# A change to a kernel

A Trainium2 kernel in raw Bass for eight cores. Each change is traced through the code before it is run; then its result is given, and at the end why.

## The inputs

From the reference program:

~~~python
D_MODEL = 1024
BATCH = 1
SEQ = 16384
DEPTH = 1
DEC_BATCH = 32
DEC_SEQ = 1
PAST_LEN = 16384
W_ATT = D_MODEL // 2
HD_ATT = 64
H_ATT = W_ATT // HD_ATT
DILATIONS = ((128, 1), (512, 4), (2048, 16))
MAX_WINDOW = max(w for w, _ in DILATIONS)
Q_BLOCK = 128
N_BUCKETS = 32
MAX_EXACT = N_BUCKETS // 2
BUCKET_MAX_DIST = MAX_WINDOW
W_RET = D_MODEL - W_ATT
H_RET = 4
DK_RET = W_RET // H_RET
DV_RET = W_RET // H_RET
RET_CHUNK = 128
ROPE_BASE = 10000.0
W_MIX = W_ATT + W_RET
D_FF = 4 * D_MODEL
SPLITS = (W_ATT, W_ATT, W_ATT, H_RET * DK_RET, H_RET * DK_RET, H_RET * DV_RET, H_RET * DV_RET)
D_IN = sum(SPLITS)
ALPHA = (2.0 * DEPTH) ** 0.25
BETA = (8.0 * DEPTH) ** -0.25
LN_EPS = 1e-5
GN_EPS = 1e-6
F32 = jnp.float32
def setup_inputs(seed: int = 0) -> dict:
    key = jax.random.key(seed)
    ks = jax.random.split(key, 16)
    nrm = jax.random.normal
    win_buf = min(MAX_WINDOW, PAST_LEN)
    col_scale = np.ones((D_IN,), np.float32)
    offs = np.cumsum((0,) + SPLITS)
    col_scale[offs[2]:offs[3]] = BETA
    col_scale[offs[5]:offs[6]] = BETA
    return {
        'x_prompt': nrm(ks[0], (BATCH, SEQ, D_MODEL), F32),
        'x_sample': nrm(ks[1], (DEC_BATCH, DEC_SEQ, D_MODEL), F32),
        'cache_kv_win': nrm(ks[2], (DEPTH, DEC_BATCH, win_buf, 2, H_ATT, HD_ATT), F32),
        'state_ret': 0.5 * nrm(ks[3], (DEPTH, DEC_BATCH, H_RET, DK_RET, DV_RET), F32),
        'w_in': nrm(ks[4], (DEPTH, D_MODEL, D_IN), F32) * D_MODEL ** -0.5 * jnp.asarray(col_scale),
        'rel_bias': 0.5 * nrm(ks[5], (N_BUCKETS, H_ATT), F32),
        'w_out': nrm(ks[6], (DEPTH, W_MIX, D_MODEL), F32) * W_MIX ** -0.5 * BETA,
        'ln1_g': 1.0 + 0.05 * nrm(ks[7], (DEPTH, D_MODEL), F32),
        'ln1_b': 0.02 * nrm(ks[8], (DEPTH, D_MODEL), F32),
        'w_up': nrm(ks[9], (DEPTH, D_MODEL, D_FF), F32) * D_MODEL ** -0.5,
        'w_down': nrm(ks[10], (DEPTH, D_FF, D_MODEL), F32) * D_FF ** -0.5 * BETA,
        'ln2_g': 1.0 + 0.05 * nrm(ks[11], (DEPTH, D_MODEL), F32),
        'ln2_b': 0.02 * nrm(ks[12], (DEPTH, D_MODEL), F32),
    }
~~~

## The kernel

This version passes the check below. Parts that the changes do not touch are left out, as marked.

~~~python
import math
import numpy as np
import concourse.bass as bass
import concourse.mybir as mybir
from concourse.bass_utils import run_bass_kernel_spmd
F32 = mybir.dt.float32
BF16 = mybir.dt.bfloat16
ALU = mybir.AluOpType
AF = mybir.ActivationFunctionType
AX = mybir.AxisListType
NCORES = 8
NHALO = 42
HJ = (6, 11, 21, 42)
T = 2048
ALPHA = 2.0 ** 0.25
# ... lines 16 to 19 left out
class Count:
    def __init__(self, sem):
        self.sem = sem
        self.n = 0
    def up(self, ins):
        self.n += 1
        ins.then_inc(self.sem, 1)
    def hold(self, e):
        e.wait_ge(self.sem, self.n)
# ... lines 29 to 41 left out
def first_plan():
# ... lines 43 to 64 left out
    samp_units = [("q", NHALO), ("k", NHALO), ("sv", NHALO), ("qr", NHALO), ("kr", NHALO), ("vr", NHALO), ("gate", NHALO)]
    own_units = [[(what, NHALO + 1 + i) for what in ("gate", "vr", "qr", "kr")] for i in range(16)]
    place, act_after, dve_after, bank, before = {}, {}, {}, {}, {}
    na = nd = 0
    last = {}
    for u in sum(halo_units, []) + sum(group_units, []) + samp_units + sum(own_units, []):
        place[u] = len(place)
        second = u[0] in ("qr", "kr", "vr", "gate") and u[1] > NHALO
        bank[u] = 4 + place[u] % 2 if second else 1 + place[u] % 4
        before[u] = last.get(bank[u])
        last[bank[u]] = u
        own_rows = (u[0] == "kT" and u[1] >= 4) or (u[0] == "v" and u[1] >= 16)
        na += u[0] in ("kT", "qT", "q", "v", "vr", "gate")
        nd += u[0] in ("qr", "kr", "k", "sv", "gate") or own_rows
# ... lines 79 to 81 left out
COL = {"q": 0, "qT": 0, "k": 1, "kT": 1, "v": 2, "sv": 2, "qr": 3, "kr": 4, "vr": 5, "gate": 6}
def build():
# ... lines 84 to 90 left out
    xo = din("xo", [T, 1024]).ap()
    xs = din("xs", [128, 1024]).ap()
# ... lines 93 to 118 left out
    y_p = dout("y_p", [T, 1024]).ap()
    y_s = dout("y_s", [4, 1024]).ap()
    kTp = dout("kTp", [512, T]).ap()
    vp = dout("vp", [T, 512]).ap()
# ... lines 123 to 126 left out
    OB = [dscr("OB%d" % i, [T, VROW], F32) for i in range(2)]
    OL = dscr("OL", [T + 128, 512], F32).ap()
    GS = dscr("GS", [T + 128, 512], BF16).ap()
    ATTt = dscr("ATT", [T + 128, 512], BF16)
# ... lines 131 to 141 left out
    def sem(name):
        return nc.alloc_semaphore(name=name)
# ... lines 144 to 174 left out
    KT = az.get(4 * 4096, BF16).rearrange("p (c t) -> p c t", c=4)
    QT = az.get(4 * 2048, BF16).rearrange("p (c r a) -> p c r a", c=4, r=4)
    EB = ay.get(3 * 8 * 256, BF16).rearrange("p (i h q) -> p i h q", i=3, h=8)
# ... lines 178 to 200 left out
    SLOT = [0, 2, 1, 3, 4, 6, 5, 7]
# ... lines 202 to 263 left out
    yacc = [ay.get(1024, F32) for _ in range(2)] + [az.get(1024, F32) for _ in range(5)]
    ln1g_sb, ln1b_sb, ln2g_sb, ln2b_sb = [az.get(1024, F32) for _ in range(4)]
# ... lines 266 to 268 left out
    ot2 = [az.get(512, F32) for _ in range(2)]
# ... lines 270 to 345 left out
    for p in range(NHALO):
# ... lines 347 to 349 left out
        if p in near_at:
            g, q = divmod(near_at.index(p), 4)
# ... lines 352 to 390 left out
    def sp_first(e):
        consts = [(vtab, c_vtab), (kdec, c_kdec), (identf, c_ident), (jflip, c_jflip), (delta, c_delta), (drow, c_drow)]
        def stored(u):
# ... lines 394 to 418 left out
            elif what == "gate":
                e.wait_ge(s_evd, dve_after[u])
                e.dma_start(out=GS[T:T + 128, :], in_=g_s).then_inc(s_sqw, 16)
        cs_in(e, 0)
        for dst, src in consts:
            e.dma_start(out=dst, in_=src).then_inc(s_const, 16)
# ... lines 425 to 553 left out
    def act_read(e, u):
# ... lines 555 to 557 left out
        src = ps[bank[u]]
        e.wait_ge(s_pj, place[u] + 1)
        if what == "kT":
            if u[1] >= 4:
                e.wait_ge(s_evd, dve_after[u])
            ins = e.activation(out=KT[:, u[2], u[1] * 512:(u[1] + 1) * 512], in_=src, func=AF.Copy)
        elif what == "qT":
            ins = e.activation(out=QT[:, u[2], :, (u[1] - 4) * 128:(u[1] - 3) * 128],
                               in_=src.rearrange("p (a r) -> p r a", r=4), func=AF.Copy, scale=0.125)
        elif what == "q":
            e.wait_ge(s_kTo[3], 16 * 4)
            ins = e.activation(out=sq_f, in_=src, func=AF.Copy, scale=0.125)
        elif what == "v":
# ... lines 571 to 576 left out
            ins = e.activation(out=va[:, :, 0:64], in_=src.rearrange("p (h d) -> p h d", h=8), func=AF.Copy)
        elif what == "vr" and u[1] == P_SAMP:
            e.wait_ge(s_kTo[2], 16 * 4)
            ins = e.activation(out=v_f, in_=src, func=AF.Copy)
        elif what == "vr":
# ... lines 582 to 584 left out
            ins = e.activation(out=v_bb[r % 3][:, c0:512], in_=src[:, c0:512], func=AF.Copy)
        else:
            if u[1] >= P_OWN + 1:
                e.wait_ge(s_evd, dve_after["gate", u[1] - 1])
            ins = e.activation(out=th_s if u[1] == P_SAMP else th, in_=src, func=AF.Tanh, scale=0.5)
# ... lines 590 to 596 left out
    def act_first(e, own):
        for what, x in first:
# ... lines 599 to 605 left out
            elif what == "flip":
                e.wait_ge(s_flip, x + 1)
                dst, src = EB[:, x // 8, SLOT[x % 8], :], ps[5][:, 0:256]
                if x < 8:
                    dst = dst.rearrange("p (k r a) -> p k r a", k=2, r=4)
                    src = src.rearrange("p (k a r) -> p k r a", k=2, r=4)
                e.activation(out=dst, in_=src, func=AF.Copy).then_inc(s_eba, 1)
        e.wait_ge(s_vm, 3)
        e.activation(out=mfin[0:1, 3:4], in_=mfin[0:1, 3:4], func=AF.Sqrt).then_inc(s_am, 1)
    def dve_read(e, u):
        what = u[0]
        src = ps[bank[u]]
        if what == "kT" and u[1] >= 4:
# ... lines 619 to 621 left out
            e.tensor_copy(out=k_f4[u[2]], in_=src).then_inc(s_evd, 1)
        elif what == "k":
            e.wait_ge(s_pj, place[u] + 1)
            e.wait_ge(s_kTo[0], 16 * 4)
            e.tensor_copy(out=k_f4[0], in_=src).then_inc(s_evd, 1)
        elif what == "v" and u[1] >= 16:
# ... lines 628 to 631 left out
            e.tensor_copy(out=v_f2[i % 2], in_=src).then_inc(s_evd, 1)
        elif what == "sv":
            e.wait_ge(s_pj, place[u] + 1)
            e.wait_ge(s_vpo[0], 16 * 8)
            e.tensor_copy(out=v_f2[0], in_=src).then_inc(s_evd, 1)
        elif what == "gate":
# ... lines 638 to 642 left out
            e.scalar_tensor_tensor(out=dst, in0=t, scalar=1.0, in1=src, op0=ALU.add, op1=ALU.mult).then_inc(s_evd, 1)
        elif what in ("qr", "kr"):
# ... lines 645 to 652 left out
            psv = src.rearrange("p (h two d) -> p h two d", h=4, two=2)
# ... lines 654 to 661 left out
    def dve_state(e, p):
# ... lines 663 to 670 left out
        for h in range(h0s[p], 4):
            hs = slice(h * 128, (h + 1) * 128)
            if kind == "own":
                ins = e.scalar_tensor_tensor(out=S_f[:, hs], in0=S_f[:, hs], scalar=float(GAM[h] ** 128),
                                             in1=ps[b][:, hs], op0=ALU.mult, op1=ALU.add)
            else:
                ins = e.scalar_tensor_tensor(out=S_f[:, hs], in0=ps[b][:, hs],
                                             scalar=float(GAM[h] ** (128 * (NHALO - 1 - idx))),
                                             in1=S_f[:, hs], op0=ALU.mult, op1=ALU.add)
        ins.then_inc(s_S, 1)
    def dve_first(e, own):
# ... lines 682 to 684 left out
        own.hold(e)
# ... lines 686 to 703 left out
        own.up(e.tensor_reduce(out=mfin[0:8, 0:1], in_=mxn[0:8, 5:12:2], axis=AX.X, op=ALU.max))
        own.up(e.tensor_reduce(out=mfin[0:8, 1:2], in_=mxn[0:8, 4:12:2], axis=AX.X, op=ALU.max))
        own.up(e.tensor_reduce(out=mfin[0:8, 2:3], in_=mxn[0:8, 0:4], axis=AX.X, op=ALU.max))
        own.hold(e)
# ... lines 708 to 711 left out
        own.up(e.tensor_copy(out=mfin[0:1, 5:7], in_=ps[7][0:1, 0:2]))
        own.hold(e)
# ... lines 714 to 717 left out
        own.up(e.tensor_copy(out=negm, in_=ps[6][:, 0:1]))
    def pool_combine(e, u):
# ... lines 720 to 727 left out
        elif what in ("qr", "kr"):
# ... lines 729 to 739 left out
            e.tensor_tensor(out=dv[:, h0:4, 1, :], in0=rv[2], in1=rv[3], op=ALU.add).then_inc(s_rot, 1)
# ... lines 741 to 747 left out
    def pool_first(e, own):
# ... lines 749 to 761 left out
        def squares(u):
            what, g = u
            for c in range(4):
# ... lines 765 to 769 left out
                if what == "kT":
                    src = KT[:, c, g * 512:(g + 1) * 512]
                else:
                    src = QT[:, c, :, (g - 4) * 128:(g - 3) * 128]
                    dst = dst.rearrange("p (r a) -> p r a", r=4)
                e.tensor_tensor(out=dst, in0=src, in1=src, op=ALU.mult).then_inc(s_sqd, 1)
# ... lines 776 to 788 left out
        for what, x in first:
# ... lines 790 to 801 left out
            elif what == "taps":
# ... lines 803 to 807 left out
                for i, dil in enumerate(DILS):
                    src = bass.AP(cache, (b * 2048 + 2048 - 128 * dil) * 1024, [[dil * 1024, 128], [1, 1024]])
                    e.dma_start(out=taps[3 * b + i], in_=src).then_inc(s_taps, 16)
# ... lines 811 to 841 left out
    def sp_sample(e):
        e.wait_ge(s_oret, 1)
        e.dma_start(out=OL[T:T + 128, :], in_=oret_s).then_inc(s_out, 16)
# ... lines 845 to 851 left out
        e.dma_start(out=ATT[T:T + 128, :], in_=att_ns).then_inc(s_out, 16)
        e.wait_ge(s_out, 80)
    def pool_sample(e):
        e.tensor_scalar(out=krot_f, in0=krot_f, scalar1=float(128.0 ** -0.5), scalar2=None, op0=ALU.mult).then_inc(s_krs, 1)
    def dve_sample(e, own):
# ... lines 857 to 871 left out
        for b in range(4):
            for i in range(3):
                k = 3 * b + i
                own.up(e.tensor_tensor(out=prod2[k % 2], in0=taps[k][:, 0:512], in1=qbc[:, b, :], op=ALU.mult))
                own.hold(e)
                e.tensor_reduce(out=Lall[:, i, b * 8:(b + 1) * 8], in_=prod2[k % 2].rearrange("p (h d) -> p h d", h=8),
                                axis=AX.X, op=ALU.add).then_inc(s_lg, 1)
        e.wait_ge(s_qkv32, 48)
        e.wait_ge(s_bs, 1)
        own.up(e.tensor_tensor(out=prod1[S32, :], in0=k32[S32, :], in1=q32[S32, :], op=ALU.mult))
        own.hold(e)
        own.up(e.tensor_reduce(out=sm[S32, 0:1], in_=prod1[S32, :], axis=AX.X, op=ALU.add))
        own.hold(e)
        own.up(e.tensor_scalar(out=Lg[S32, 128:387:129], in0=bs_sb[S32, 128:387:129], scalar1=sm[S32, 0:1], scalar2=None,
                               op0=ALU.add))
        e.wait_ge(s_ltr, 1)
        for i in range(3):
            ts = slice(i * 129, i * 129 + 128)
            own.up(e.tensor_tensor(out=Lg[S32, ts], in0=bs_sb[S32, ts], in1=ps[1][0:32, i * 128:(i + 1) * 128], op=ALU.add))
        own.hold(e)
        own.up(e.tensor_reduce(out=sm[S32, 1:2], in_=Lg[S32], axis=AX.X, op=ALU.max))
        own.hold(e)
        e.tensor_scalar(out=sm[S32, 2:3], in0=sm[S32, 1:2], scalar1=-1.0, scalar2=None, op0=ALU.mult).then_inc(s_mx, 1)
        e.wait_ge(s_krs, 1)
        own.up(e.tensor_tensor(out=prod4[0:4, :], in0=qrot_f[0:4, :], in1=krot_f[0:4, :], op=ALU.mult))
        own.hold(e)
        own.up(e.tensor_reduce(out=qk[0:4, :], in_=prod4[0:4, :].rearrange("p (h d) -> p h d", h=4), axis=AX.X, op=ALU.add))
        own.hold(e)
        own.up(e.tensor_tensor(out=oin[0:4, :].rearrange("p (h d) -> p h d", h=4),
                               in0=v_f[0:4, :].rearrange("p (h d) -> p h d", h=4),
                               in1=qk[0:4, :].unsqueeze(2).broadcast_to([4, 4, 128]), op=ALU.mult))
        e.wait_ge(s_scr, 1)
        e.wait_ge(s_sin, 32)
        own.up(e.tensor_tensor(out=oret_s[0:4, :], in0=ps[3][0:4, :], in1=gam[0:4, :], op=ALU.mult))
        own.hold(e)
        e.tensor_tensor(out=oret_s[0:4, :], in0=oret_s[0:4, :], in1=oin[0:4, :], op=ALU.add).then_inc(s_oret, 1)
        e.wait_ge(s_pp, 1)
        own.up(e.tensor_tensor(out=sm[S32, 4:5], in0=Pp[S32, 128:129], in1=Pp[S32, 257:258], op=ALU.add))
        own.hold(e)
        own.up(e.tensor_tensor(out=sm[S32, 4:5], in0=sm[S32, 4:5], in1=Pp[S32, 386:387], op=ALU.add))
        own.up(e.reciprocal(out=sm[S32, 5:6], in_=sm[S32, 3:4]))
        own.hold(e)
        e.wait_ge(s_ptr, 2)
        for b in range(4):
            hs = slice(b * 8, (b + 1) * 8)
            src = ps[2][:, 0:96].rearrange("p (i m) -> p i m", i=3)[:, :, hs]
            own.up(e.tensor_copy(out=pz_hi[:, :, b, hs], in_=src))
            own.hold(e)
            e.tensor_tensor(out=pz_lo[:, :, b, hs], in0=src, in1=pz_hi[:, :, b, hs], op=ALU.subtract).then_inc(s_pz, 1)
        for b in range(4):
            e.wait_ge(s_skv, b + 1)
            for h in range(4):
                hs = slice(h * 128, (h + 1) * 128)
                ins = e.scalar_tensor_tensor(out=st[:, b * 4 + h, :], in0=st[:, b * 4 + h, :], scalar=float(GAM[h]),
                                             in1=ps[4 + b][:, hs], op0=ALU.mult, op1=ALU.add)
            ins.then_inc(s_snew, 1)
        e.wait_ge(s_spv, 1)
        own.up(e.tensor_tensor(out=prod4[S32, :], in0=ps[0][0:32, :], in1=hmask[S32, :], op=ALU.mult))
        own.hold(e)
        own.up(e.tensor_reduce(out=o32[S32], in_=prod4[S32, :].rearrange("p (h d) -> p d h", h=8), axis=AX.X, op=ALU.add))
        own.hold(e)
        own.up(e.scalar_tensor_tensor(out=o32[S32], in0=v32[S32, :], scalar=sm[S32, 4:5], in1=o32[S32], op0=ALU.mult, op1=ALU.add))
        own.hold(e)
# ... lines 935 to 1021 left out
    def sp_second(e):
# ... lines 1023 to 1056 left out
        for H in range(NH + 1):
            i, r = divmod(H, R)
# ... lines 1059 to 1067 left out
            if r == 2 and own(i):
                e.wait_ge(s_evd, dve_after["gate", P_OWN + i])
# ... lines 1070 to 1078 left out
    def pe_second(e):
# ... lines 1080 to 1143 left out
        for H in range(NH + 1):
            i, r = divmod(H, R)
            if H < NH:
                score(*divmod(H, 2))
# ... lines 1148 to 1150 left out
            if H:
                value(*divmod(H - 1, 2))
# ... lines 1153 to 1160 left out
    def act_second(e):
# ... lines 1162 to 1178 left out
        for H in range(NH):
            i, r = divmod(H, R)
            exps(*divmod(H, 2))
            if r == 0 and own(i - 2):
                out_copy(i - 2)
            if r == 1 and own(i):
                act_read(e, ("gate", P_OWN + i))
# ... lines 1186 to 1191 left out
    def dve_second(e):
        def out(b):
# ... lines 1194 to 1199 left out
                    e.wait_ge(s_obw[b % 2], ob_stored(b // 2))
                e.tensor_copy(out=dst, in_=o).then_inc(s_od, 1)
            else:
                m = b - 32
                e.wait_ge(s_obs, m + 1)
                if m < 2:
                    e.wait_ge(s_obw[b % 2], ob_stored(16))
                else:
                    e.wait_ge(s_at1, m - 1)
                e.tensor_tensor(out=dst, in0=ob_in[m % 2][0].rearrange("p (two x) -> p two x", two=2), in1=o,
                                op=ALU.add).then_inc(s_od, 1)
                e.wait_ge(s_od, b + 1)
                e.reciprocal(out=rden[m % 2], in_=ob_st[b % 2].rearrange("p (h d) -> p h d", h=8)[:, :, 64]).then_inc(s_rd, 1)
        def weights(b, half):
            hsl = slice(half * 1024, (half + 1) * 1024)
            e.wait_ge(s_exp, 2 * b + half + 1)
            if b >= 2:
                e.wait_ge(s_pv, 2 * (b - 2) + half + 1)
            e.tensor_tensor(out=PTm[b % 2][:, hsl], in0=Pexp[b % 2][:, hsl],
                            in1=EB[:, blocks[b][0], half * 4:(half + 1) * 4, :].rearrange("p h q -> p (h q)"),
                            op=ALU.mult).then_inc(s_ptm, 1)
        def q_decayed(i):
            e.wait_ge(s_kqT, i + 1)
            if i >= 2:
                e.wait_ge(s_ro, i - 1)
            if i == 0:
                e.wait_ge(s_const2, 32)
            e.tensor_tensor(out=gT2[i % 2][:, 0:512], in0=kqT[:, 0:512], in1=qdec, op=ALU.mult).then_inc(s_qd, 1)
        def scores_decayed(i):
            e.wait_ge(s_sc, i + 1)
            if i:
                e.wait_ge(s_ro, i)
            e.tensor_tensor(out=sT_b, in0=ps[7], in1=dmt, op=ALU.mult).then_inc(s_sT, 1)
        for H in range(NH + 1):
            i, r = divmod(H, R)
            if r == 0 and own(i - 1):
                dve_read(e, ("kr", P_OWN + i - 1))
            if r == 2 and own(i):
                dve_read(e, ("gate", P_OWN + i))
            if r == 2 and own(i - 2):
                dve_state(e, P_OWN + i - 2)
            if r == 3 and own(i - 1):
                q_decayed(i - 1)
            if r == 4 and own(i - 1):
                scores_decayed(i - 1)
            if H < NH:
                weights(*divmod(H, 2))
            if r == 3 and own(i):
                dve_read(e, ("qr", P_OWN + i))
            if H % 2 == 0 and H:
                out(H // 2 - 1)
    def pool_second(e):
        def load_x(i):
            if i >= 3:
                e.wait_ge(s_pj, place["kr", P_OWN + i - 3] + 1)
            e.dma_start(out=xown[i % 3].rearrange("p c t -> p (c t)"), in_=xt[NHALO + i]).then_inc(s_xo[i % 3], 16)
        load_x(0)
        load_x(1)
        for H in range(NH + 1):
            i, r = divmod(H, R)
            if r == 0 and own(i):
                if i + 2 < 16:
                    load_x(i + 2)
                if 2 <= i < 10:
                    c = i - 2
                    e.dma_start(out=w_out_sb[:, c, :], in_=w_out[c * 128:(c + 1) * 128, :]).then_inc(s_wo, 16)
            if r == 0 and own(i - 1):
                pool_combine(e, ("kr", P_OWN + i - 1))
            if r == 4 and own(i):
                pool_combine(e, ("qr", P_OWN + i))
            if H >= 64 and H % 2 == 0 and H < NH:
                m = H // 2 - 32
                e.wait_ge(s_obi[m % 2], 32 * (m // 2 + 1))
                e.tensor_tensor(out=ob_in[m % 2][0], in0=ob_in[m % 2][0], in1=ob_in[m % 2][1], op=ALU.add).then_inc(s_obs, 1)
            if H >= 66 and H % 2 == 0:
                n = H // 2 - 33
                e.wait_ge(s_rd, n + 1)
                if n >= 2:
                    e.wait_ge(s_attw[n % 2], 16 * (n // 2))
                e.tensor_tensor(out=att_st[n % 2].rearrange("p (h d) -> p h d", h=8),
# ... lines 1280 to 1285 stand in the diff
    s_ot, s_at, s_xf = s_attw, s_olw, s_obw + s_obi
    OT0, AT0, XF0 = 128, 128, (ob_stored(16), ob_stored(16), 256, 256)
    s_gt = [sem("gate_in%d" % i) for i in range(2)]
    s_gvar = sem("group_var")
    s_gsd = sem("group_sd")
    s_gn = sem("group_normed")
    s_yrb = sem("gated")
    s_ytr = sem("gated_transposed")
    s_yT = sem("gated_T_copied")
    s_mix = sem("mixed")
    s_rr = sem("residual_summed")
# ... lines 1297 to 1302 stand in the diff
    s_up = sem("up_projected")
    s_ups = sem("sample_up_projected")
    s_rel = sem("relu_done")
    s_rels = sem("sample_relu_done")
    s_hT = sem("squared")
    s_hTs = sem("sample_squared")
    s_dn = sem("down_projected")
    s_dns = sem("sample_down_projected")
    s_yad = sem("y_added")
    s_yads = sem("sample_y_added")
    s_nrm = sem("y_normed")
    s_aff = sem("y_affine")
    s_y = [sem("y_stored%d" % i) for i in range(7)]
    def bank_use(g, kind, k):
        return g * 40 + (k if kind == "up" else 32 + k)
    def bank_freed(e, use):
        if use < 4:
            return
        g, k = divmod(use - 4, 40)
        if k < 32:
            e.wait_ge(s_rel, g * 32 + k + 1)
# ... lines 1324 to 1356 stand in the diff
        for dst, src in ((ln1g_sb, ln1g), (ln1b_sb, ln1b), (ln2g_sb, ln2g), (ln2b_sb, ln2b)):
            e.dma_start(out=dst, in_=bass.AP(src, 0, [[0, 128], [1, 1024]])).then_inc(s_lnp, 16)
        tile_in(2)
        x_in(2)
        for q in range(3, 7):
            tile_in(q)
            if q < 6:
                x_in(q)
        for g in range(4):
            for t in range(4):
                if 7 + 4 * g + t < NQ:
                    tile_in(7 + 4 * g + t)
                if 6 + 4 * g + t < NQ:
                    x_in(6 + 4 * g + t)
        for i in range(7):
            e.wait_ge(s_y[i], 16 * len([q for q in range(NQ) if q % 7 == i]))
    def pe_output(e):
        def gated(q):
            e.wait_ge(s_yrb, q + 1)
            if q:
                e.wait_ge(s_yT, q)
            e.wait_ge(s_at[q % 2], AT0 + 16 * (q // 2 + 1))
            for c in range(4):
                e.transpose(psb[6][:, c * 128:(c + 1) * 128], att_t2[q % 2][:, c * 128:(c + 1) * 128], identb)
            for h in range(4):
                ins = e.transpose(psb[6][:, 512 + h * 128:640 + h * 128], yrb2[q % 2][:, h * 128:(h + 1) * 128], identb)
# ... lines 1383 to 1390 stand in the diff
                if q >= 2:
                    e.wait_ge(s_rr, 2 * (q - 2) + half + 1)
                if q >= 5:
                    e.wait_ge(s_rr, 2 * (q - 1) + half + 1)
                for c in range(8):
                    ins = e.matmul(ps[b], lhsT=gT2[q % 2][:, c * 128:(c + 1) * 128], rhs=w_out_sb[:, c, nsl],
                                   start=c == 0, stop=c == 7)
                ins.then_inc(s_mix, 1)
        def x1_transposes(q):
            e.wait_ge(s_x1b, q + 1)
            if q:
# ... lines 1402 to 1414 stand in the diff
                    e.wait_ge(s_wup[rk % 4], 16 * (rk // 4 + 1))
                use = bank_use(g, "up", k)
                bank_freed(e, use)
                if use == 0:
                    e.wait_ge(s_rr, 8)
# ... lines 1420 to 1437 stand in the diff
                ins.then_inc(s_dns, 1)
        def down(rd):
            g, t = divmod(rd, 4)
            e.wait_ge(s_hT, 32 * (g + 1))
            for half in range(2):
                use = bank_use(g, "down", 2 * t + half)
                bank_freed(e, use)
                for c in range(32):
                    ins = e.matmul(ps[use % 4], lhsT=hT[:, c, t * 128:(t + 1) * 128],
                                   rhs=wdn[:, c, half * 512:(half + 1) * 512], start=c == 0, stop=c == 31)
# ... lines 1448 to 1473 stand in the diff
            e.wait_ge(s_gvar, q + 1)
            e.activation(out=gst[:, 32:36], in_=gst[:, 32:36], func=AF.Sqrt).then_inc(s_gsd, 1)
        def gated_T(q):
            e.wait_ge(s_ytr, q + 1)
            if q >= 2:
                e.wait_ge(s_mix, 2 * (q - 1))
            e.activation(out=gT2[q % 2], in_=psb[6], func=AF.Copy).then_inc(s_yT, 1)
        def ln_sd(which, q):
            k = ln_no[which, q]
            e.wait_ge(s_var, k + 1)
            e.activation(out=stats[:, 14:15], in_=stats[:, 14:15], func=AF.Sqrt).then_inc(s_sd, 1)
        def x1_bf16(q):
            e.wait_ge(s_ln, q + 1)
            if q:
                e.wait_ge(s_x1t, q)
# ... lines 1489 to 1507 stand in the diff
                e.wait_ge(s_up, hk + 1)
# ... lines 1509 to 1550 stand in the diff
                own.up(e.bn_stats(out=gst[:, h * 6:h * 6 + 6], in_=o[:, h * 128:(h + 1) * 128]))
            own.hold(e)
            for h in range(4):
# ... lines 1554 to 1559 stand in the diff
            own.up(e.scalar_tensor_tensor(out=gst[:, 36:40], in0=gst[:, 24:32:2], scalar=-1.0, in1=gst[:, 32:36],
                                          op0=ALU.mult, op1=ALU.mult))
            own.hold(e)
            for h in range(4):
                hs = slice(h * 128, (h + 1) * 128)
# ... lines 1565 to 1571 stand in the diff
            own.hold(e)
# ... lines 1573 to 1578 stand in the diff
            own.up(e.scalar_tensor_tensor(out=stats[:, 15:16], in0=stats[:, 12:13], scalar=-1.0, in1=stats[:, 14:15],
                                          op0=ALU.mult, op1=ALU.mult))
            own.hold(e)
            return e.tensor_scalar(out=src, in0=src, scalar1=stats[:, 14:15], scalar2=stats[:, 15:16], op0=ALU.mult, op1=ALU.add)
        def ln1(q):
            e.wait_ge(s_xf[q % 4], XF0[q % 4] + 16 * (q // 4 + 1))
            for half in range(2):
                nsl = slice(half * 512, (half + 1) * 512)
                e.wait_ge(s_mix, 2 * q + half + 1)
# ... lines 1588 to 1610 stand in the diff
                e.wait_ge(s_dn, n)
# ... lines 1612 to 1638 stand in the diff
            e.wait_ge(s_gn, q + 1)
            e.wait_ge(s_gt[sl], 16 * (q // 2 + 1))
            if q >= 2:
                e.wait_ge(s_ytr, q - 1)
            e.tensor_tensor(out=yrb2[sl], in0=ot2[sl], in1=gt2[sl], op=ALU.mult).then_inc(s_yrb, 1)
        def up(g):
            for k in range(32):
                hk = 32 * g + k
                e.wait_ge(s_rel, hk + 1)
                if g:
                    e.wait_ge(s_dn, 8 * g)
# ... lines 1650 to 1683 stand in the diff
            sp_first(e)
            barrier(e, 1)
            sp_sample_loads(e)
            sp_sample(e)
            barrier(e, 2)
            sp_second(e)
            barrier(e, 3)
            sp_output(e)
        @block.tensor
        def _(e):
            pe_first(e)
            barrier(e, 1)
            pe_sample(e)
            barrier(e, 2)
            pe_second(e)
            barrier(e, 3)
            pe_output(e)
        @block.scalar
        def _(e):
            own = Count(c_act)
            act_first(e, own)
            barrier(e, 1)
            act_sample(e)
            barrier(e, 2)
            act_second(e)
            barrier(e, 3)
            act_output(e)
        @block.vector
        def _(e):
            own = Count(c_dve)
            dve_first(e, own)
            barrier(e, 1)
            dve_sample(e, own)
            barrier(e, 2)
            dve_second(e)
            barrier(e, 3)
            dve_output(e, own)
        @block.gpsimd
        def _(e):
            own = Count(c_pool)
            pool_first(e, own)
            barrier(e, 1)
            pool_sample(e)
            barrier(e, 2)
            pool_second(e)
            barrier(e, 3)
            pool_output(e, own)
    return nc
def _t5_bucket(dist):
    dist = np.asarray(dist)
    d_f = np.maximum(dist, 1).astype(np.float32)
    large = 16 + (np.log(d_f / np.float32(16)) / np.float32(math.log(2048 / 16)) * np.float32(16)).astype(np.int32)
    large = np.minimum(large, 31)
    return np.where(dist < 16, dist, large)
def _constants(core):
    c = {}
    c["c_ident"] = np.eye(128, dtype=np.float32)
    c["c_jflip"] = np.ascontiguousarray(np.eye(128, dtype=np.float32)[::-1])
    half = 64
    inv_freq = (np.float32(1.0) / (np.float32(10000.0) ** np.linspace(0.0, 1.0, half, dtype=np.float32))).astype(np.float32)
    cs = np.zeros((NHALO + 17, 128, 2, 64), np.float32)
    for ti in range(NHALO + 17):
        if ti < NHALO + 16:
            pos = (core * T - NHALO * 128 + ti * 128 + np.arange(128)).astype(np.float32)
        else:
            pos = np.full(128, 16384, np.float32)
        ang = (pos[:, None] * inv_freq[None, :]).astype(np.float32)
        cs[ti, :, 0, :] = np.cos(ang)
        cs[ti, :, 1, :] = np.sin(ang)
    c["c_cs"] = cs.reshape((NHALO + 17) * 128, 128)
    vt = np.ones((128, 33), np.float32)
    if core == 0:
        vt[:, 0:16] = 0.0
    c["c_vtab"] = vt
    lg = np.log(np.array(GAM, np.float64))
    kk = np.arange(128)[:, None]
    qq = np.arange(128)[None, :]
    dmt = np.zeros((128, 4, 128), np.float64)
    qdec = np.zeros((128, 4, 128), np.float64)
    kdec = np.zeros((128, 4, 128), np.float64)
# ... lines 1764 to 1805 left out
def kernel(x_prompt, x_sample, cache_kv_win, state_ret, w_in, rel_bias, w_out,
# ... lines 1807 to 1814 left out
    for c in range(NCORES):
        m = {}
        m["xo"] = xp[c * T:(c + 1) * T]
        xh_ = np.zeros((NHALO * 128, 1024), np.float32)
        lo = c * T - NHALO * 128
        if c > 0:
            xh_[max(0, -lo):] = xp[max(lo, 0):c * T]
        xs = np.zeros((128, 1024), np.float32)
        xs[0:4] = x_sample[c * 4:(c + 1) * 4, 0]
        m["xs"] = xs
        rows = np.concatenate([xh_, m["xo"], xs], axis=0)
# ... lines 1826 to 1841 left out
    y_prompt = np.concatenate([R[c]["y_p"] for c in range(NCORES)], axis=0)[None]
    y_sample = np.concatenate([R[c]["y_s"] for c in range(NCORES)], axis=0)[:, None, :]
    kv_win_prompt = np.stack([R[7]["kTp"].T.reshape(2048, 8, 64), R[7]["vp"].reshape(2048, 8, 64)], axis=1)[None, None]
# ... lines 1845 to 1850 left out
~~~

## The check

Each version is built for the chip and then run in the instruction-level simulator with its race detector on. The run must end, and the outputs must be finite and agree with the reference within bounds. A version can fail by a data race, a semaphore race, a deadlock, NaN or inf, wrong values, a read of memory that it has not written, or a refusal by the build. The simulator fills memory that was never written with NaN and refuses most reads of bytes that still belong to an earlier tile. The race detector takes semaphore waits and drains, with what follows from them, as order. Queue order serves between TensorE's matmuls and transposes, except in the row-tile case below; on another engine it does not order a compute instruction's write after an earlier compute instruction's read, whatever the distance. It also counts as data races, when nothing orders them, two engines on one PSUM bank and 32-partition quadrant, reads included; two matmuls from different row tiles of one tiling mode into one bank and quadrant; and two Pool instructions in which different Q7 cores both read or both write the same 16 partitions, the cores being counted from each operand's start partition. A wait on an engine's compute instruction covers its earlier compute instructions. Most reads of SBUF or PSUM bytes last written under another tensor's name are refused, padding included.

## Change 1, to the kernel above

~~~diff
--- before.py
+++ after.py
@@ -1280,6 +1280,11 @@
                                 in0=ob_st[n % 2].rearrange("p (h d) -> p h d", h=8)[:, :, 0:64],
                                 in1=rden[n % 2].unsqueeze(2).broadcast_to([128, 8, 64]), op=ALU.mult).then_inc(s_at1, 1)
     NQ = 17
+    SMP = 16
+    def brought(rd):
+        return [4 + rd] if rd < 11 else [15, SMP] if rd == 11 else []
+    def finished(q):
+        return q + 1 if q < 12 else 13 if q == SMP else q + 2
     s_wd = sem("w_down_in")
     s_wup = [sem("wup_in%d" % i) for i in range(4)]
     s_lnp = sem("ln_params_in")
@@ -1297,6 +1302,7 @@
     s_var = sem("ln_var")
     s_sd = sem("ln_sd")
     s_ln = sem("ln1_done")
+    s_ln0 = sem("ln1_normed")
     s_x1b = sem("x1_bf16")
     s_x1t = sem("x1_transposed")
     s_x1T = sem("x1T_copied")
@@ -1324,33 +1330,32 @@
         else:
             e.wait_ge(s_yad, g * 8 + k - 32 + 1)
     ln_no = {}
-    for q in range(5):
+    for q in range(4):
         ln_no[1, q] = len(ln_no)
     for rd in range(16):
-        if 5 + rd < NQ:
-            ln_no[1, 5 + rd] = len(ln_no)
-        if rd == 0:
-            ln_no[2, 0] = len(ln_no)
-        ln_no[2, 1 + rd] = len(ln_no)
+        for a in brought(rd):
+            ln_no[1, a] = len(ln_no)
+        if rd == 12:
+            ln_no[2, SMP] = len(ln_no)
+        ln_no[2, rd] = len(ln_no)
     def mix_banks(q):
         return (0, 1) if q in (1, 3) else (4, 5)
     def sp_output(e):
         def tile_in(q):
-            sl, ti = q % 2, q - 1
+            sl = q % 2
             if q >= 2:
                 e.wait_ge(s_yrb, q - 1)
                 e.wait_ge(s_ytr, q - 1)
-            grow = ti * 128 if q else T
+            grow = q * 128 if q < SMP else T
             e.dma_start(out=ot2[sl], in_=OL[grow:grow + 128, :]).then_inc(s_ot[sl], 16)
             e.dma_start(out=att_t2[sl], in_=ATT[grow:grow + 128, :]).then_inc(s_at[sl], 16)
             e.dma_start(out=gt2[sl], in_=GS[grow:grow + 128, :]).then_inc(s_gt[sl], 16)
         def x_in(q):
-            ti = q - 1
             if q >= 7:
                 e.wait_ge(s_y[q % 7], 16 * (q // 7))
             if q >= 4:
                 e.wait_ge(s_rr, 2 * (q - 3))
-            e.dma_start(out=yacc[q % 7], in_=xo[ti * 128:(ti + 1) * 128, :] if q else xs).then_inc(s_xf[q % 4], 16)
+            e.dma_start(out=yacc[q % 7], in_=xo[q * 128:(q + 1) * 128, :] if q < SMP else xs).then_inc(s_xf[q % 4], 16)
         for q in range(2):
             tile_in(q)
             x_in(q)
@@ -1383,8 +1388,6 @@
             ins.then_inc(s_ytr, 1)
         def mix(q):
             e.wait_ge(s_yT, q + 1)
-            if q == 5:
-                e.wait_ge(s_rels, 1)
             for half in range(2):
                 nsl = slice(half * 512, (half + 1) * 512)
                 b = mix_banks(q)[half]
@@ -1402,13 +1405,13 @@
                 e.wait_ge(s_x1T, q)
             for c in range(8):
                 cs = slice(c * 128, (c + 1) * 128)
-                if q:
+                if q < SMP:
                     ins = e.transpose(psb[7][:, cs], x1b[:, cs], identb)
                 else:
                     ins = e.transpose(psb[7][:, c * 4:(c + 1) * 4], x1b[0:4, cs], identb[0:4, 0:4])
             ins.then_inc(s_x1t, 1)
         def up(g):
-            e.wait_ge(s_x1T, 5 + 4 * g)
+            e.wait_ge(s_x1T, 4 + 4 * g if g < 3 else NQ)
             for k in range(32):
                 rk = (32 * g + k) // 2
                 if k % 2 == 0:
@@ -1420,18 +1423,16 @@
                 for c in range(8):
                     ins = e.matmul(ps[use % 4], lhsT=wup[rk % 4][:, k % 2, c, :], rhs=x1T[:, c, :], start=c == 0, stop=c == 7)
                 ins.then_inc(s_up, 1)
-                if g == 0:
+                if g == 3:
                     if k == 0:
-                        e.wait_ge(s_rr, 10)
+                        e.wait_ge(s_rr, 2 * NQ)
                     for c in range(8):
                         ins = e.matmul(ps[5][:, k * 4:(k + 1) * 4], lhsT=wup[rk % 4][:, k % 2, c, :], rhs=x1T_s[:, c, :],
                                        start=c == 0, stop=c == 7)
                     ins.then_inc(s_ups, 1)
         def down_sample():
             e.wait_ge(s_hTs, 1)
-            e.wait_ge(s_wd, 128)
             for half in range(2):
-                e.wait_ge(s_rr, 11 + half)
                 for c in range(32):
                     ins = e.matmul(ps[4 + half][0:4, :], lhsT=hT_s[:, c * 4:(c + 1) * 4],
                                    rhs=wdn[:, c, half * 512:(half + 1) * 512], start=c == 0, stop=c == 31)
@@ -1448,26 +1449,25 @@
                 ins.then_inc(s_dn, 1)
         gated(0)
         e.wait_ge(s_wo, 128)
-        for q in range(5):
+        for q in range(4):
             mix(q)
             gated(q + 1)
             if q:
                 x1_transposes(q - 1)
-        x1_transposes(4)
+        x1_transposes(3)
         for rd in range(16):
-            a = 5 + rd
             if rd % 4 == 0:
                 up(rd // 4)
-            if a < NQ:
-                if a == 6:
-                    e.wait_ge(s_yads, 2)
+            for a in brought(rd):
                 mix(a)
-            if a + 1 < NQ:
-                gated(a + 1)
+                if a + 1 < NQ:
+                    gated(a + 1)
             if rd == 0:
+                e.wait_ge(s_wd, 128)
+            if rd == 12:
                 down_sample()
             down(rd)
-            if a < NQ:
+            for a in brought(rd):
                 x1_transposes(a)
     def act_output(e):
         def group_sd(q):
@@ -1489,19 +1489,19 @@
             e.activation(out=x1b, in_=yacc[q % 7], func=AF.Copy).then_inc(s_x1b, 1)
         def x1_T(q):
             e.wait_ge(s_x1t, q + 1)
-            if q == 0:
+            if q == SMP:
                 ins = e.activation(out=x1T_s.rearrange("p c t -> p (c t)"), in_=psb[7][:, 0:32], func=AF.Copy)
             else:
-                t = (q - 1) % 4
+                t = q % 4
                 ins = e.activation(out=x1T[:, :, t * 128:(t + 1) * 128], in_=psb[7].rearrange("p (c t) -> p c t", c=8),
                                    func=AF.Copy)
             ins.then_inc(s_x1T, 1)
         def y_out(q):
-            e.wait_ge(s_aff, q + 1)
-            if q:
-                e.dma_start(out=y_p[(q - 1) * 128:q * 128, :], in_=yacc[q % 7]).then_inc(s_y[q % 7], 16)
+            e.wait_ge(s_aff, finished(q))
+            if q < SMP:
+                e.dma_start(out=y_p[q * 128:(q + 1) * 128, :], in_=yacc[q % 7]).then_inc(s_y[q % 7], 16)
             else:
-                e.dma_start(out=y_s, in_=yacc[0][0:4, :]).then_inc(s_y[0], 16)
+                e.dma_start(out=y_s, in_=yacc[q % 7][0:4, :]).then_inc(s_y[q % 7], 16)
         def up(g):
             for k in range(32):
                 hk = 32 * g + k
@@ -1509,42 +1509,45 @@
                 if hk >= 2:
                     e.wait_ge(s_hT, hk - 1)
                 e.activation(out=relu_t[hk % 2], in_=ps[bank_use(g, "up", k) % 4], func=AF.Relu).then_inc(s_rel, 1)
-            if g == 0:
+            if g == 3:
                 e.wait_ge(s_ups, 32)
                 e.activation(out=relu_s, in_=ps[5][:, 0:128], func=AF.Relu).then_inc(s_rels, 1)
         group_sd(0)
         group_sd(1)
         gated_T(0)
-        for q in range(5):
+        for q in range(4):
             gated_T(q + 1)
             if q:
                 x1_T(q - 1)
             ln_sd(1, q)
+            group_sd(q + 2)
             x1_bf16(q)
-            group_sd(q + 2)
-        x1_T(4)
+        x1_T(3)
         for rd in range(16):
-            a = 5 + rd
             if rd:
                 y_out(rd - 1)
             if rd % 4 == 0:
                 up(rd // 4)
-            if a + 1 < NQ:
-                gated_T(a + 1)
-            if a < NQ:
+            for a in brought(rd):
+                if a + 1 < NQ:
+                    gated_T(a + 1)
                 ln_sd(1, a)
-                x1_bf16(a)
-            if a + 2 < NQ:
-                group_sd(a + 2)
-            if rd == 0:
-                ln_sd(2, 0)
-            ln_sd(2, 1 + rd)
-            if a < NQ:
+                if a + 2 < NQ:
+                    group_sd(a + 2)
+                if a < SMP:
+                    x1_bf16(a)
+            if rd == 12:
+                ln_sd(2, SMP)
+            ln_sd(2, rd)
+            for a in brought(rd):
+                if a == SMP:
+                    x1_bf16(a)
                 x1_T(a)
+            if rd == 14:
+                y_out(SMP)
         y_out(15)
-        y_out(16)
     def dve_output(e, own):
-        def group_norm(q):
+        def group_stats(q):
             o = ot2[q % 2]
             e.wait_ge(s_ot[q % 2], OT0 + 16 * (q // 2 + 1))
             for h in range(4):
@@ -1554,6 +1557,8 @@
                 own.up(e.bn_aggr(out=gst[:, 24 + 2 * h:26 + 2 * h], in_=gst[:, h * 6:h * 6 + 6]))
             own.hold(e)
             e.tensor_scalar(out=gst[:, 32:36], in0=gst[:, 25:33:2], scalar1=1e-6, scalar2=4.0, op0=ALU.add, op1=ALU.mult).then_inc(s_gvar, 1)
+        def group_norm(q):
+            o = ot2[q % 2]
             e.wait_ge(s_gsd, q + 1)
             own.up(e.reciprocal(out=gst[:, 32:36], in_=gst[:, 32:36]))
             own.hold(e)
@@ -1565,7 +1570,7 @@
                 ins = e.tensor_scalar(out=o[:, hs], in0=o[:, hs], scalar1=gst[:, 32 + h:33 + h],
                                       scalar2=gst[:, 36 + h:37 + h], op0=ALU.mult, op1=ALU.add)
             ins.then_inc(s_gn, 1)
-        def layer_norm(which, q):
+        def layer_stats(q):
             src = yacc[q % 7]
             own.up(e.bn_stats(out=stats[:, 0:6], in_=src[:, 0:512]))
             own.up(e.bn_stats(out=stats[:, 6:12], in_=src[:, 512:1024]))
@@ -1573,6 +1578,8 @@
             own.up(e.bn_aggr(out=stats[:, 12:14], in_=stats[:, 0:12]))
             own.hold(e)
             e.tensor_scalar(out=stats[:, 14:15], in0=stats[:, 13:14], scalar1=1e-5, scalar2=None, op0=ALU.add).then_inc(s_var, 1)
+        def layer_norm(which, q):
+            src = yacc[q % 7]
             e.wait_ge(s_sd, ln_no[which, q] + 1)
             own.up(e.reciprocal(out=stats[:, 14:15], in_=stats[:, 14:15]))
             own.hold(e)
@@ -1588,23 +1595,34 @@
                 e.scalar_tensor_tensor(out=yacc[q % 7][:, nsl], in0=yacc[q % 7][:, nsl], scalar=float(ALPHA),
                                        in1=ps[mix_banks(q)[half]], op0=ALU.mult, op1=ALU.add).then_inc(s_rr, 1)
             e.wait_ge(s_rr, 2 * q + 2)
-            own.up(layer_norm(1, q))
-            if q == 0:
-                e.wait_ge(s_lnp, 64)
-            own.hold(e)
-            own.up(e.tensor_tensor(out=yacc[q % 7], in0=yacc[q % 7], in1=ln1g_sb, op=ALU.mult))
-            own.hold(e)
-            e.tensor_tensor(out=yacc[q % 7], in0=yacc[q % 7], in1=ln1b_sb, op=ALU.add).then_inc(s_ln, 1)
+            layer_stats(q)
+            if q + 2 < NQ:
+                group_stats(q + 2)
+            if q < 4:
+                layer_norm(1, q).then_inc(s_ln0, 1)
+            else:
+                own.up(layer_norm(1, q))
+            if q + 2 < NQ:
+                group_norm(q + 2)
+            if q >= 4:
+                if q == 4:
+                    e.wait_ge(s_ln, 4)
+                own.hold(e)
+                own.up(e.tensor_tensor(out=yacc[q % 7], in0=yacc[q % 7], in1=ln1g_sb, op=ALU.mult))
+                own.hold(e)
+                e.tensor_tensor(out=yacc[q % 7], in0=yacc[q % 7], in1=ln1b_sb, op=ALU.add).then_inc(s_ln, 1)
         def ln2_sample():
+            y = yacc[SMP % 7][0:4, :]
             for half in range(2):
                 nsl = slice(half * 512, (half + 1) * 512)
                 e.wait_ge(s_dns, half + 1)
-                e.scalar_tensor_tensor(out=yacc[0][0:4, nsl], in0=yacc[0][0:4, nsl], scalar=float(ALPHA),
+                e.scalar_tensor_tensor(out=y[:, nsl], in0=y[:, nsl], scalar=float(ALPHA),
                                        in1=ps[4 + half][0:4, :], op0=ALU.mult, op1=ALU.add).then_inc(s_yads, 1)
             e.wait_ge(s_yads, 2)
-            layer_norm(2, 0).then_inc(s_nrm, 1)
+            layer_stats(SMP)
+            layer_norm(2, SMP).then_inc(s_nrm, 1)
         def ln2(q):
-            g, t = divmod(q - 1, 4)
+            g, t = divmod(q, 4)
             for half in range(2):
                 nsl = slice(half * 512, (half + 1) * 512)
                 n = 8 * g + 2 * t + half + 1
@@ -1612,27 +1630,25 @@
                 e.scalar_tensor_tensor(out=yacc[q % 7][:, nsl], in0=yacc[q % 7][:, nsl], scalar=float(ALPHA),
                                        in1=ps[bank_use(g, "down", 2 * t + half) % 4], op0=ALU.mult, op1=ALU.add).then_inc(s_yad, 1)
             e.wait_ge(s_yad, n)
+            layer_stats(q)
             layer_norm(2, q).then_inc(s_nrm, 1)
-        group_norm(0)
-        group_norm(1)
-        for q in range(5):
+        for q in range(2):
+            group_stats(q)
+            group_norm(q)
+        for q in range(4):
             ln1(q)
-            group_norm(q + 2)
         for rd in range(16):
-            a = 5 + rd
-            if a < NQ:
+            for a in brought(rd):
                 ln1(a)
-            if a + 2 < NQ:
-                group_norm(a + 2)
-            if rd == 0:
+            if rd == 12:
                 ln2_sample()
-            ln2(1 + rd)
+            ln2(rd)
     def pool_output(e, own):
         def ring(k):
             if k >= 4:
                 e.wait_ge(s_up, 2 * (k - 3))
-                if k <= 19:
-                    e.wait_ge(s_ups, 2 * (k - 3))
+                if k >= 52:
+                    e.wait_ge(s_ups, 2 * (k - 51))
             e.dma_start(out=wup[k % 4].rearrange("p k c f -> p (k c f)"), in_=w_up[k % 16]).then_inc(s_wup[k % 4], 16)
         def gate(q):
             sl = q % 2
@@ -1650,34 +1666,41 @@
                 e.tensor_tensor(out=hT[:, k, :], in0=relu_t[hk % 2], in1=relu_t[hk % 2], op=ALU.mult).then_inc(s_hT, 1)
                 if k % 2 and hk // 2 + 4 < 64:
                     ring(hk // 2 + 4)
-            if g == 0:
+            if g == 3:
                 e.wait_ge(s_rels, 1)
                 e.tensor_tensor(out=hT_s, in0=relu_s, in1=relu_s, op=ALU.mult).then_inc(s_hTs, 1)
         def affine(q):
-            e.wait_ge(s_nrm, q + 1)
+            e.wait_ge(s_nrm, finished(q))
             own.up(e.tensor_tensor(out=yacc[q % 7], in0=yacc[q % 7], in1=ln2g_sb, op=ALU.mult))
             own.hold(e)
             e.tensor_tensor(out=yacc[q % 7], in0=yacc[q % 7], in1=ln2b_sb, op=ALU.add).then_inc(s_aff, 1)
+        def affine1(q):
+            if q == 0:
+                e.wait_ge(s_lnp, 64)
+            e.wait_ge(s_ln0, q + 1)
+            own.up(e.tensor_tensor(out=yacc[q % 7], in0=yacc[q % 7], in1=ln1g_sb, op=ALU.mult))
+            own.hold(e)
+            e.tensor_tensor(out=yacc[q % 7], in0=yacc[q % 7], in1=ln1b_sb, op=ALU.add).then_inc(s_ln, 1)
         gate(0)
         gate(1)
         for k in range(4):
             ring(k)
-        for q in range(5):
+        for q in range(4):
+            affine1(q)
             gate(q + 2)
-            for b in ((0, 1), (2, 3), (4, 5), (6,), (7,))[q]:
+            for b in (2 * q, 2 * q + 1):
                 e.dma_start(out=wdn[:, 4 * b:4 * b + 4, :].rearrange("p c n -> p (c n)"), in_=w_down[b]).then_inc(s_wd, 16)
-        e.wait_ge(s_lnp, 64)
         for rd in range(16):
-            a = 5 + rd
             if rd % 4 == 0:
                 up(rd // 4)
-            if rd >= 1:
-                affine(rd)
-            if a + 2 < NQ:
-                gate(a + 2)
-            if rd == 0:
-                affine(0)
-        affine(16)
+            if rd == 13:
+                affine(SMP)
+            if rd:
+                affine(rd - 1)
+            for a in brought(rd):
+                if a + 2 < NQ:
+                    gate(a + 2)
+        affine(15)
     with nc.Block() as block:
         @block.sync
         def _(e):
~~~

### Trace

1. Hunks in order.
 - `SMP = 16`, `brought(rd)`, `finished(q)`: the sample tile moves from q=0 to q=16.
 - New semaphore `s_ln0`.
 - `ln_no` renumbered; `mix_banks` unchanged.
 - `sp_output`: rows `q * 128`, sample at T; `yacc[q % 7]`.
 - `pe_output`: waits on `s_rels` and `s_yads` dropped from mix; `up` waits on `s_x1T` 4+4g, or 17 at g=3; sample up-projection (bank 5) at g=3; `down_sample` (banks 4, 5) at rd 12; four tiles before the rounds.
 - `act_output`: `x1_T` slice `q % 4`, `y_out` waits `finished(q)`, loops reordered.
 - `dve_output`: `group_norm` and `layer_norm` split into stats and norm; tiles 0 to 3 leave the first affine to Pool.
 - `pool_output`: `affine1`, `ring` waiting on `s_ups` from k=52, `affine(rd - 1)` after `up`.

2. Numbering. `brought` gives 4..14 for rd 0..10, 15 and 16 at rd 11, then nothing. `ln_no`: tiles 0..3 take 0..3; rd 0 gives (1,4)=4 and (2,0)=5; rd 11 gives (1,15), (1,16), (2,11); rd 12 gives (2,16), (2,12). DVE runs ln1(15), ln1(16), ln2(11), then `ln2_sample`, ln2(12): the same order. ACT's `ln_sd` calls follow it too. `finished`: tiles 0..11 are counts 1..12, SMP is 13, tile 12 is 14. This matches Pool's order, with `affine(SMP)` at rd 13 before `affine(12)`. The numbers agree.

3. Is the input slot free? `x_in(16)` uses slot 2, previously tiles 2 and 9, and waits `s_y[2]` >= 32. The final wait for slot 2 counts q = 2, 9, 16, so 48. `s_xf` keeps thresholds by q//4. This closes.

4. PSUM banks. mix(0), mix(2) use 4, 5; mix(1), mix(3) use 0, 1. mix(3) waits `s_rr` 3+half, so bank 0 or 1 was read by ln1(1). `up(0)` at use 0 waits `s_rr` 8, all halves of tiles 0..3, so banks 0 and 1 are free. mix(4) waits `s_rr` 5+half for ln1(2); mix(5) onward waits for the tile before. Sample matmuls into bank 5 at g=3 wait `s_rr` 34, after the last mix is read. `down_sample` waits `s_hTs`, which follows `s_rels`, ACT's read of bank 5. The dropped waits guarded uses that have gone. This closes.

5. x1T. `x1_T(4)` overwrites slice 0 that `up(0)` reads. It waits `s_x1t` 5, raised by a PE transpose issued after `up(0)`; the Trainium skill's TensorE page states that MATMULs start and complete in program order. At rd 11, `x1_transposes(16)` waits `s_x1b` 17 and `s_x1T` 16; ACT does x1_T(15), then x1_bf16(16), then x1_T(16). No cycle there.

6. DVE split. Does `group_stats(q+2)` between `layer_stats` and `layer_norm` disturb anything? It uses `gst` and `ot2`, while the layer uses `stats` and `yacc`. The write of `gst[:, 32:36]` follows two `own.hold` waits, and those waits cover the earlier `group_norm` reads, since a wait on an engine's compute instruction covers its earlier compute instructions. `stats[:, 14:15]` is likewise rewritten after two holds. ACT takes `ln_sd(1,q)` then `group_sd(q+2)`, the order in which DVE raises `s_var` and `s_gvar`. This closes.

7. `s_ln` has two incrementers: Pool for tiles 0..3, DVE from tile 4. DVE waits `s_ln` 4 before its first increment, so the counts are ordered. That wait also orders ln2(0)'s read of `yacc[0]` after Pool's affine. Pool waits `s_lnp` 64 before reading `ln1g_sb`; DVE's later read follows through `s_ln`. `affine1` operands are all SBUF, legal for Pool.

8. First phase, trips 0 and 1. Pool `affine1(0)` needs `s_ln0` 1 from ln1(0); that needs mix(0) and `s_sd` 1, after ACT's gated_T(1), which needs gate(1), already issued. gate(2) needs `s_gn` 3 from ln1(0). PE gated(2) then runs, x1_transposes(0) follows, and ACT's x1_T(0) is met. The last trip q=3 provides gate(5), which rd 0's gated(5) needs. This phase proceeds.

9. Rounds 0 to 3 and the output affine. ACT begins each round with
`if rd: y_out(rd - 1)`, then `if rd % 4 == 0: up(rd // 4)`.
Pool begins with `up(rd // 4)`, then `affine(rd - 1)`.
 - rd 1: ACT y_out(0) waits `s_aff` 1; Pool rd 1 has no `up`, and runs affine(0) after ln2(0). It passes.
 - rd 2, rd 3: y_out(1) and y_out(2) wait 2 and 3; Pool runs affine(1), affine(2). They pass, with `s_aff` = 3 after Pool's rd 3.

10. rd 4. Can y_out(3) be met? It waits `s_aff` >= finished(3) = 4. Only `affine` raises `s_aff`, and the fourth call, affine(3), stands in Pool's rd 4 after `up(1)`. Pool's `up(1)` at k=0 has hk=32 and executes `e.wait_ge(s_rel, hk + 1)`, so `s_rel` >= 33. ACT's `up(0)` raised `s_rel` to 32, and the 33rd increment is the first RELU of ACT's `up(1)`, which is queued after y_out(3). ACT holds at `s_aff` 4 and Pool at `s_rel` 33, each needing the other.

11. Does anything else raise either semaphore? `s_rel` is raised only in ACT's `up`; `affine1` raises `s_ln`, not `s_aff`. Both queues run in order, so neither engine skips its wait. The old code ran affine(0) at rd 0 and affine(rd) at rd, so by the end of Pool's rd 3 `s_aff` was 4 and ACT's y_out(3) at rd 4 was already met. Moving the sample tile took away that one-tile lead: tile rd-1 now gets its affine in round rd, behind `up`.

12. Remaining places. rd 8 and rd 12 have the same shape (y_out(7) against `up(2)`, y_out(11) against `up(3)`). `ring(52)` waits `s_ups` 2, raised in PE's `up(3)`, in step with its `s_up` count; the earlier hang comes first.

13. Weighing. No unordered access turned up in the first phase or rounds 0 to 3. The cycle at rd 4 does not depend on timing: ACT waits for Pool's affine(3), and Pool waits for ACT's RELU 32. The forecast is a hang with `s_aff` at 3 and `s_rel` at 32.

Verdict before the run: it deadlocks (chance of passing: 3 in 100).

### Result

The version deadlocked.

~~~text
DeadlockException: Deadlock detected!
simulate(): machine quiescent with 5 timeline(s) still parked — deadlock:
  Core 0: ACT waits for PL, PL waits for ACT.
  Core 0: ACT is stuck at I-10822 (EventSemaphore, just before kernel.py:1502): y_affine (Sem246) is 3 and must be >= 4. PL I-15186 (TensorTensor, kernel.py:1676) would add 1, but comes 131 instructions after I-15055, where PL is stuck; 13 more instructions would add to it.
  Core 0: PL is stuck at I-15055 (EventSemaphore, just before kernel.py:1666): relu_done (Sem237) is 32 and must be >= 33. ACT I-10826 (Activation, kernel.py:1511) would add 1, but comes 4 instructions after I-10822, where ACT is stuck; 95 more instructions would add to it.
  Core 0: PE is stuck at I-7291 (EventSemaphore, just before kernel.py:1424): relu_done (Sem237) is 32 and must be >= 33. ACT I-10826 (Activation, kernel.py:1511) would add 1, but comes 4 instructions after I-10822, where ACT is stuck; 95 more instructions would add to it.
  Core 0: DVE is stuck at I-13411 (EventSemaphore, just before kernel.py:1595): mixed (Sem226) is 16 and must be >= 17. PE I-7566 (Matmult, kernel.py:1399) would add 1, but comes 275 instructions after I-7291, where PE is stuck; 17 more instructions would add to it.
  Core 0: SP is stuck at I-857 (EventSemaphore, just before kernel.py:1350): gated_transposed (Sem224) is 9 and must be >= 10. PE I-7587 (Matmult, kernel.py:1387) would add 1, but comes 296 instructions after I-7291, where PE is stuck; 7 more instructions would add to it.
~~~

## Trying a fix

Step 10 found this fault. ACT's I-10822 wants y_affine 4 from affine(3); PL's I-15055 wants relu_done 33 from `up(1)`. PE, DVE and SP stall behind. A repair can let ACT raise `s_rel` first; moving `y_out` keeps Pool's order and mends rounds 8 and 12 too.

~~~diff
--- before.py
+++ after.py
@@ -1525,8 +1525,8 @@
         x1_T(3)
         for rd in range(16):
+            if rd % 4 == 0:
+                up(rd // 4)
             if rd:
                 y_out(rd - 1)
-            if rd % 4 == 0:
-                up(rd // 4)
             for a in brought(rd):
                 if a + 1 < NQ:
~~~

ACT and Pool now both run `up` before the affine and its store, so the cycle has no edge left. affine(3) needs only ln2(3), finished with round 3. The later store cannot starve SP: `x_in` needs tile q - 7, stored rounds earlier. `relu_t` keeps its `s_hT` waits. The risk left lies in rounds 11 to 15, which have not yet run: the sample's counts and the storage of its buffers. The counts close when recounted. Chance of passing: 87 in 100.

The patched version passed the check.

The run confirms that the cycle at round 4 is gone and that rounds 8 and 12 and the sample's rounds complete; the patched version was not run on a chip. For tile 16 the store that `x_in` needs comes only one round earlier: ACT stores tile 9 in round 10, and tile 16 is brought in round 11. The patch cures the fault: nothing is undone and no wait is loosened. At rounds 4, 8 and 12 it gives up issuing the store of tile `rd - 1` ahead of ACT's `up`. Moving Pool's `affine(rd - 1)` ahead of its `up` is the other place.

## Why change 1 failed

The deciding rule comes from the code and the message: each engine's queue stops at an unmet wait. Before the change Pool called `affine(0)` in round 0 and `affine(rd)` in each later round, so the increments that ACT's round-4 store needs stood ahead of Pool's `up(1)`. A chip would hang too; the debugging skill page lists unsatisfiable semaphore waits as a cause of hangs (chip not run).

The trace in hindsight. Steps 10 and 11 decided it, and both hold. Step 11's account of the old lead recounts: `affine(0)` in round 0 and `affine(1)` to `affine(3)` in rounds 1 to 3 make 4. Step 12's rounds 8 and 12 recount alike: `finished(7)` is 8 against 7 calls queued before Pool's `up(2)`, and `finished(11)` is 12 against 11 before `up(3)`. The first result never reached them, and the patched version passes through both. Its passing run settles for the simulator the places that steps 3 to 7 closed; the bank, `s_ln` and `x1T` orders drew no objection. The trace named no fault of another kind.

To carry over. When a change renumbers tiles in a software pipeline, recount at each round boundary how many increments the other engine has queued before its own blocking phase, since a lost one-tile lead can close a cycle between two in-order queues.
